# A change to a kernel

A Trainium2 kernel in raw Bass. Each change is traced through the code before it is run; then its result is given, and at the end why.

## The inputs

From the reference program:

~~~python
D_MODEL = 1024
BATCH = 1
SEQ = 256
DEPTH = 1
CHUNK = 64
Q_BLOCK = 128
EPS = 1e-6
SB_HEADS = 8
SB_HEAD_DIM = 64
SB_WIDTH = SB_HEADS * SB_HEAD_DIM
MLA_HEADS = 8
MLA_NOPE_DIM = 64
MLA_ROPE_DIM = 32
MLA_QK_DIM = MLA_NOPE_DIM + MLA_ROPE_DIM
MLA_V_DIM = 64
MLA_Q_LORA = 384
MLA_KV_LORA = 256
MLA_WIDTH = MLA_HEADS * MLA_V_DIM
ROPE_THETA = 10000.0
IN_COLS = (SB_WIDTH, SB_WIDTH, SB_WIDTH,
           MLA_Q_LORA, MLA_KV_LORA, MLA_ROPE_DIM,
           D_MODEL, D_MODEL)
IN_WIDTH = sum(IN_COLS)
IN_SPLITS = tuple(int(c) for c in np.cumsum(IN_COLS)[:-1])
N_EXPERTS = 32
TOP_K = 4
D_FF = 1024
SWIGLU_LIMIT = 7.0
SWIGLU_ALPHA = 1.702
EXPERT_BLOCK = 256
kernel_name = "hybrid_stickbreak_mla_moe_block"
_drawn_inputs = setup_inputs
def setup_inputs(seed: int = 0) -> dict:
    key = jax.random.key(seed)
    ks = jax.random.split(key, 22)
    def dense(k, shape, fan_in):
        return jax.random.normal(k, shape, jnp.float32) * (fan_in ** -0.5)
    def gain(k, shape):
        return 1.0 + 0.05 * jax.random.normal(k, shape, jnp.float32)
    def small(k, shape):
        return 0.01 * jax.random.normal(k, shape, jnp.float32)
    offsets = jax.random.randint(ks[1], (BATCH, 1), 0, 1024, dtype=jnp.int32)
    positions = jnp.arange(SEQ, dtype=jnp.int32)[None, :] + offsets
    return {
        "x": jax.random.normal(ks[0], (BATCH, SEQ, D_MODEL), jnp.float32),
        "positions": positions,
        "g_mix": gain(ks[2], (DEPTH, D_MODEL)),
        "w_in": dense(ks[3], (DEPTH, D_MODEL, IN_WIDTH), D_MODEL),
        "g_cq": gain(ks[4], (DEPTH, MLA_Q_LORA)),
        "w_uq": dense(ks[5], (DEPTH, MLA_Q_LORA, MLA_HEADS * MLA_QK_DIM), MLA_Q_LORA),
        "g_ckv": gain(ks[6], (DEPTH, MLA_KV_LORA)),
        "w_ukv": dense(ks[7], (DEPTH, MLA_KV_LORA, MLA_HEADS * (MLA_NOPE_DIM + MLA_V_DIM)), MLA_KV_LORA),
        "g_qnorm": gain(ks[8], (DEPTH, MLA_QK_DIM)),
        "g_knorm": gain(ks[9], (DEPTH, MLA_QK_DIM)),
        "w_o_sb": dense(ks[10], (DEPTH, SB_WIDTH, D_MODEL), SB_WIDTH),
        "w_o_mla": dense(ks[11], (DEPTH, MLA_WIDTH, D_MODEL), MLA_WIDTH),
        "w_out": dense(ks[12], (DEPTH, D_MODEL, D_MODEL), D_MODEL),
        "g_ffn": gain(ks[13], (DEPTH, D_MODEL)),
        "w_router": dense(ks[14], (DEPTH, D_MODEL, N_EXPERTS), D_MODEL),
        "b_router": small(ks[15], (DEPTH, N_EXPERTS)),
        "w_up": dense(ks[16], (DEPTH, N_EXPERTS, D_MODEL, 2 * D_FF), D_MODEL),
        "b_up": small(ks[17], (DEPTH, N_EXPERTS, 2 * D_FF)),
        "w_down": dense(ks[18], (DEPTH, N_EXPERTS, D_FF, D_MODEL), D_FF),
        "b_down": small(ks[19], (DEPTH, N_EXPERTS, D_MODEL)),
    }
def setup_inputs(seed=0):
    import zlib
    import numpy as np
    out = dict(_drawn_inputs(seed))
    spreads = {}
    factors = {'g_qnorm': 3.212, 'g_knorm': 3.319, 'b_up': 8.0, 'b_down': 8.0}
    for name, (base, spread) in spreads.items():
        noise = np.random.default_rng([zlib.crc32(name.encode()), seed]).standard_normal(out[name].shape)
        drawn = base * np.exp(spread * noise) if base else spread * noise
        out[name] = __import__('jax').numpy.asarray(drawn.astype(out[name].dtype))
    for name, factor in factors.items():
        out[name] = (out[name] * factor).astype(out[name].dtype)
    return out
~~~

## The kernel

This version passes the check below. Parts that the changes do not touch are left out, as marked.

~~~python
from contextlib import ExitStack
import math
import numpy as np
from concourse import mybir
from concourse.bass import ds
ALU = mybir.AluOpType
ACT = mybir.ActivationFunctionType
AX = mybir.AxisListType
F32 = mybir.dt.float32
F32R = mybir.dt.float32r
I32 = mybir.dt.int32
P = 128
D = 1024
KD = D // P
SEQ = 256
NT = SEQ // P
EPS = 1e-6
HEADS = 8
DH = 64
SBW = HEADS * DH
ROPE = 32
HALF = ROPE // 2
DQK = DH + ROPE
CQ, CKV = 384, 256
QT, KVT = CQ // P, CKV // P
THETA = 10000.0
CHUNK = 64
TOPK = 4
NE = 32
FF = 1024
LIMIT = 7.0
ALPHA = 1.702
NEG = -1.0e30
C_Q, C_K, C_V = 0, SBW, 2 * SBW
C_CQ = 3 * SBW
C_CKV = C_CQ + CQ
C_KR = C_CKV + CKV
C_GA = C_KR + ROPE
C_GB = C_GA + D
SLOTS = 12
RAW = 6
HI_AT, HI_RING = RAW, 4
X_LO = 10
ROUTER_AT = 11
SLOT = 2048
PER_EXPERT = 12
CAP = 64
COLS = 64
ROUNDS = SEQ // CAP
MAX_EXTRA = SEQ * TOPK // CAP
RING = 6
STAGE = 2
BIG_RANK = 3.0e38
TWO_PI_1 = 6.28125
TWO_PI_2 = float(np.float32(0.0019350051879882812))
TWO_PI_3 = float(2 * math.pi - TWO_PI_1 - TWO_PI_2)
ROUNDER = 12582912.0
def plan_chunks():
    return ([("lat", i) for i in range(3)] + [("uq", i) for i in range(2)] + [("ukv", 0)]
            + [("qkv", i) for i in range(6)] + [("gate", i) for i in range(8)] + [("bup", 0)]
            + [("osb", 0), ("omla", 0), ("osb", 1), ("omla", 1)]
            + [("wout", i) for i in range(4)])
def encoder_block(nc, x, positions, g_mix, w_in, g_cq, w_uq, g_ckv, w_ukv, g_qnorm, g_knorm, w_o_sb,
                  w_o_mla, w_out, g_ffn, w_router, b_router, w_up, b_up, w_down, b_down, out):
    chunks = plan_chunks()
    NCH = len(chunks)
    number = {c: n for n, c in enumerate(chunks)}
    split = [c for c in chunks if c[0] not in ("uq", "ukv", "bup")]
# ... lines 69 to 71 left out
    def sb(name, shape, dt=F32, stack=ctx):
        return stack.enter_context(nc.sbuf_tensor(name, shape, dt))
    def sem(name):
        return ctx.enter_context(nc.semaphore(name))
# ... lines 76 to 80 left out
        q.hi, q.lo = sem(tag + "_w_hi"), sem(tag + "_w_lo")
# ... lines 82 to 92 left out
    with ctx:
        ps = ctx.enter_context(nc.psum_tensor("ps", [P, 8, 512], F32))
# ... lines 95 to 97 left out
        slot = [sb(f"slot{s}", [P, SLOT]) for s in range(SLOTS)]
        ident = sb("ident", [P, P])
        ones = sb("ones", [P, P])
        before = sb("before", [P, P])
        xin = sb("xin", [P, NT, D])
# ... lines 103 to 116 left out
        def sa(name, shape, dt=F32):
            return sb(name, shape, dt, att)
# ... lines 119 to 132 left out
        stay = sa("stay", [P, 2, 384])
        prob = sa("prob", [P, 2, 384])
        probT = sa("probT", [P, 2, 384])
        neg_from = sa("neg_from", [P, P])
        neg_ones = sa("neg_ones", [P, P])
        cap_mask = sa("cap_mask", [P, 384])
        row_lo = sa("row_lo", [P, P])
        col_hi = sa("col_hi", [P, P])
        gains = sa("gains", [KD + QT + KVT, P])
        gT = sa("gT", [P, KD + QT + KVT])
        gq_bc = sa("gq_bc", [P, DQK])
        gk_bc = sa("gk_bc", [P, DQK])
        inv_freq = sa("inv_freq", [P, HALF])
        pos_i = sa("pos_i", [P, NT], I32)
        pos_f = sa("pos_f", [P, NT])
        ang = sa("ang", [P, NT, HALF])
        turns = sa("turns", [P, 2, NT, HALF])
        red = sa("red", [P, 2, NT, HALF])
        cs = sa("cs", [P, 2, NT, HALF])
        kr = sa("kr", [P, NT, ROPE])
        krr = sa("krr", [P, NT, ROPE])
        st = sa("st", [P, 160])
        lg = sa("lg", [P, NT, NE + 4])
        marked = sa("marked", [P, NT, NE + 4])
        top = sa("top", [P, NT, 8])
        key = sa("key", [P, NT, 8])
        chosen = sa("chosen", [P, NT, NE])
        expl = sa("expl", [P, NT, NE])
        k_mla = hn[:, :, 0:HEADS * DQK].rearrange("p t (h d) -> p t h d", h=HEADS)
        gates_flat = gates[:, :, :, :].rearrange("p k a s -> p (k a) s")
        cT, sqT = gates_flat[:, 0:5, :], gates_flat[:, 5:10, :]
        g_ffn_bc = kv[:, 0, :, :].rearrange("p h d -> p (h d)")
        h2T = gates_flat[:, 0:KD, :]
        att.close()
        w_hi = sb("w_hi", [P, RING, SLOT], F32R)
        hTs = sb("hTs", [P, KD, 2, COLS], F32R)
        actT = sb("actT", [P, 8, 2, COLS], F32R)
        gu_sb = sb("gu_sb", [P, 2, 1024])
        y_sb = sb("y_sb", [P, D])
        pick = sb("pick", [P, NT, COLS])
        put = sb("put", [P, NT, 2, COLS])
        putT = sb("putT", [P, SEQ])
        u = sb("u", [P, 2, 4, COLS])
        gated = sb("gated", [P, 4, COLS])
        sig = sb("sig", [P, 4, COLS])
        act32 = sb("act32", [P, 4, COLS])
        gate_wT = sb("gate_wT", [NE, SEQ])
        more = sb("more", [1, 3, (ROUNDS - 1) * NE])
        codes = sb("codes", [1, 2, (ROUNDS - 1) * NE])
        found = sb("found", [1, (ROUNDS - 1) * NE])
        loaded = [sem(f"slot{s}_loaded") for s in range(SLOTS)]
        x_in = [sem(f"x_in{t}") for t in range(NT)]
        gains_in, small_in, gffn_in, out_done = sem("gains_in"), sem("small_in"), sem("gffn_in"), sem("out_done")
        consts = sem("consts")
# ... lines 187 to 211 left out
        main = visit_semaphores("v", 0)
# ... lines 213 to 229 left out
            def view(k, n):
                return t[:, 0:k * n].rearrange("p (k n) -> p k n", k=k)
# ... lines 232 to 252 left out
        def chunk_parts(c):
            dst, _ = chunk(c)
            _, k, n = dst.shape
            return (k, n, slot[number[c] % RAW][:, 0:k * n], slot_lo[HI_AT + split_number[c] % HI_RING][:, 0:k * n],
                    slot_lo[number[c] % RAW][:, 0:k * n])
        FILL_X = 0
        FILL_LAT = 4
        FILL_UP = 7
        FILL_QKV = 15
        FILL_GATE = 21
        FILL_BUP = 29
        FILL_MIX = 30
        FILL_OUT = 38
        FILL_H2 = 42
        FILL_LOGIT = 46
        FILL_RANK = 47
        def last_fill(c):
            name, i = c
            return {"lat": FILL_LAT + i, "uq": FILL_UP + 2 * i + 1, "ukv": FILL_UP + 7, "qkv": FILL_QKV + i,
                    "gate": FILL_GATE + i, "bup": FILL_BUP, "osb": FILL_MIX + 4 * i + 3,
                    "omla": FILL_MIX + 4 * i + 3, "wout": FILL_OUT + i, "router": FILL_LOGIT,
                    }[name]
        def bank(n):
            return ps[:, n if n < FILL_LAT else n % 2, :]
        def up_piece(m):
            b = bank(FILL_UP + m)
            if m < 4:
                i, t = m // 2, m % 2
                return (q_mla[:, t, 4 * i:4 * i + 4, :], b[:, 0:384].rearrange("p (h d) -> p h d", h=4),
                        inv[:, 2 + t:3 + t])
            t, i = (m - 4) // 2, m % 2
            return (kv[:, t, 4 * i:4 * i + 4, :], b.rearrange("p (h d) -> p h d", h=4), inv[:, 4 + t:5 + t])
        PASSES = ("a", "b", "d")
        def expert_slot(kind, k, last=False):
            j = 4 * PASSES.index("a" if last else kind) + k
            return (NCH + j) % RAW if j < RAW else j
        def load_chunk(sp, kind, k, e, s, signal):
            dst = slot[s][:, :].rearrange("p (k n) -> p k n", k=2)
            if kind == "d":
                src = w_downv[e, :, 2 * k:2 * k + 2, :]
            else:
                c0 = 1024 * (kind == "b")
                src = w_upv[e, :, 2 * k:2 * k + 2, c0:c0 + 1024]
            sp.dma_start(dst, src).then_inc(signal, 16)
        def split_hi(act, q, s, n, at, arrived, times):
            act.wait_ge(arrived, 16 * times)
            free(act, q.w_used, n - RING + 1, q.spare * RING)
            act.activation(w_hi[:, at, :], slot[s][:, :], ACT.Copy).then_inc(q.hi, 1)
        def split_lo(dve, q, s, n, at, arrived, times):
            dve.wait_ge(arrived, 16 * times)
            dve.wait_ge(q.hi, n + 1)
            dve.tensor_tensor(slot_lo[s][:, :], slot[s][:, :], w_hi[:, at, :].bitcast(F32),
                              ALU.subtract).then_inc(q.lo, 1)
        def free(eng, s, n, spare):
            if isinstance(n, int) and n + spare <= 0:
                return
            eng.wait_ge(s, n + spare)
        def gather(pe, q, v, puts):
            pe.wait_ge(q.pick, v + 1)
            free(pe, q.ht_hi, v, q.spare)
            free(pe, q.ht_lo, v, q.spare)
            free(pe, q.putT, puts, q.spare)
            for k in range(KD):
                for t in range(NT):
                    mm = pe.matmul(ps[:, 2, COLS * k:COLS * k + COLS], hn[:, t, P * k:P * k + P], pick[:, t, :],
                                   start=t == 0, stop=t == NT - 1)
            mm.then_inc(q.gathered, 1)
        def product(pe, q, kind, v, first, at, pn, last=False):
# ... lines 321 to 342 left out
        def turn_up(pe, q, half, v, pn):
            pe.wait_ge(q.p_read, pn + 1 + q.spare)
            free(pe, q.u, 2 * v + half, q.spare)
            for g in range(2):
                for j in range(4):
                    c0 = 2 * P * j + g
                    o = COLS * (4 * g + j)
                    mm = pe.matmul(ps[:, 3, o:o + COLS], gu_sb[:, half, c0:c0 + 2 * P - 1:2], fold[:, :],
                                   start=True, stop=True)
            mm.then_inc(q.gu_turned, 1)
        def turn_put(pe, q, v, gathers):
            pe.wait_ge(q.put, v + 1)
            pe.wait_ge(q.ht_hi, gathers + q.spare)
            pe.wait_ge(q.ht_lo, gathers + q.spare)
            free(pe, q.putT, v, q.spare)
            for t in range(NT):
                mm = pe.transpose(ps[:, 2, P * t:P * t + P], put[:, t, :, :].rearrange("p a c -> p (a c)"), ident[:, :])
            mm.then_inc(q.put_turned, 1)
        def add_visit(pe, q, v, pn, each=None):
            pe.wait_ge(q.p_read, pn + 1 + q.spare)
            pe.wait_ge(q.putT, v + 1 + q.spare)
            for t in range(NT):
                for b in range(2):
                    mm = pe.matmul(ps[:, 4 + 2 * t + b, :], putT[:, P * t:P * t + P], y_sb[:, 512 * b:512 * b + 512],
                                   start=False, stop=False, skip_group_check=True)
                    if each is not None:
                        mm.then_inc(each, 1)
            if each is None:
                mm.then_inc(q.summed, 1)
        def copy_up(act, q, half, v, last):
            act.wait_ge(q.w_used, last + q.spare * RING)
            free(act, q.gu_turned, 2 * v + half - 1, 2 * q.spare)
            act.activation(gu_sb[:, half, :], ps[:, 0:2, :].rearrange("p b n -> p (b n)"), ACT.Copy).then_inc(q.p_read, 1)
        def copy_down(act, q, v, last):
            act.wait_ge(q.w_used, last + q.spare * RING)
            free(act, q.summed, v, q.spare)
            act.activation(y_sb[:, :], ps[:, 0:2, :].rearrange("p b n -> p (b n)"), ACT.Copy).then_inc(q.p_read, 1)
        def copy_put(act, q, v):
            act.wait_ge(q.put_turned, v + 1 + q.spare)
            free(act, q.summed, v, q.spare)
            act.activation(putT[:, :], ps[:, 2, 0:SEQ], ACT.Copy).then_inc(q.putT, 1)
        def tokens_hi(act, q, v):
            act.wait_ge(q.gathered, v + 1 + q.spare)
            act.activation(hTs[:, :, 0, :], ps[:, 2, :].rearrange("p (k c) -> p k c", k=KD), ACT.Copy
                           ).then_inc(q.ht_hi, 1)
        def sigmoid(act, q, m):
            act.wait_ge(q.glu, m + 1)
            act.activation(sig[:, :, :], u[:, 0, :, :], ACT.Sigmoid, scale=ALPHA).then_inc(q.sig, 1)
        def act_hi(act, q, half, m):
            act.wait_ge(q.act, m + 1)
            act.activation(actT[:, 4 * half:4 * half + 4, 0, :], act32[:, :, :], ACT.Copy).then_inc(q.act_hi, 1)
        def build_pick(dve, q, v, column):
            free(dve, q.gathered, v, q.spare)
            for t in range(NT):
                ins = dve.tensor_scalar(pick[:, t, :], slot_no[:, 0, :], rank_v[:, t, ds(column, 1)], None, ALU.is_equal)
            ins.then_inc(q.pick, 1)
        def build_put(dve, q, v, column, e):
            free(dve, q.put_turned, v, q.spare)
            for t in range(NT):
                ins = dve.tensor_scalar(put[:, t, :, :], slot_no[:, :, :], rank_v[:, t, ds(column, 1)],
                                        gate_w[:, t, ds(e, 1)], ALU.is_equal, ALU.mult)
            ins.then_inc(q.put, 1)
        def tokens_lo(dve, q, v):
            dve.wait_ge(q.ht_hi, v + 1 + q.spare)
            dve.tensor_tensor(hTs[:, :, 1, :], ps[:, 2, :].rearrange("p (k c) -> p k c", k=KD),
                              hTs[:, :, 0, :].bitcast(F32), ALU.subtract).then_inc(q.ht_lo, 1)
        def gate_up(dve, q, half, m, e):
            dve.wait_ge(q.gu_turned, m + 1 + 2 * q.spare)
            bias = b_upT[:, half, :, :, ds(e, 1)].to_broadcast([P, 2, 4, COLS])
            dve.tensor_tensor(u[:, :, :, :], ps[:, 3, :].rearrange("p (g j c) -> p g j c", g=2, j=4), bias, ALU.add
                              ).then_inc(q.u, 1)
            dve.wait_ge(q.u, m + 1 + q.spare)
            dve.tensor_scalar(u[:, 0, :, :], u[:, 0, :, :], LIMIT, None, ALU.min).then_inc(q.glu, 1)
            dve.tensor_scalar(u[:, 1, :, :], u[:, 1, :, :], LIMIT, -LIMIT, ALU.min, ALU.max).then_inc(q.lin, 1)
            dve.wait_ge(q.glu, m + 1)
            dve.wait_ge(q.lin, m + 1)
            dve.scalar_tensor_tensor(out=gated[:, :, :], in0=u[:, 1, :, :], scalar=1.0, in1=u[:, 0, :, :],
                                     op0=ALU.add, op1=ALU.mult).then_inc(q.gated, 1)
        def times_sigmoid(dve, q, m):
            dve.wait_ge(q.sig, m + 1)
            dve.wait_ge(q.gated, m + 1)
            dve.tensor_tensor(act32[:, :, :], gated[:, :, :], sig[:, :, :], ALU.mult).then_inc(q.act, 1)
        def act_lo(dve, q, half, m):
            dve.wait_ge(q.act_hi, m + 1)
            dve.tensor_tensor(actT[:, 4 * half:4 * half + 4, 1, :], act32[:, :, :],
                              actT[:, 4 * half:4 * half + 4, 0, :].bitcast(F32), ALU.subtract).then_inc(q.act_lo, 1)
        rank_v = rank_in[:, :, :, :].rearrange("p t r e -> p t (r e)")
        PASS_AT = {"a": 0, "b": 4, "d": 8}
        def first_chunk(i, kind):
            if isinstance(i, int) and i == 0:
                return PASS_AT[kind]
            if isinstance(i, int) and i == NE:
                return 12 * NE - 4
            return 12 * i - 4 + PASS_AT[kind]
        def place(i, kind):
            return (PASS_AT[kind] - 4 * (not (isinstance(i, int) and i == 0))
                    - 8 * (isinstance(i, int) and i == NE)) % RING
        def pass_number(i, kind):
            if isinstance(i, int) and i == 0:
                return PASS_AT[kind] // 4
            if isinstance(i, int) and i == NE:
                return 3 * NE - 1
            return 3 * i - 1 + PASS_AT[kind] // 4
        def arrival(i, kind, k):
            last = isinstance(i, int) and i == NE
            s = expert_slot(kind, k, last)
            before_experts = len(range(s, NCH, RAW)) if s < RAW else int(s == ROUTER_AT)
            return s, loaded[s], before_experts + (NE + 1 if last else i if kind == "d" else i + 1)
        def hi(act, i, kind, k):
            s, arrived, times = arrival(i, kind, k)
            split_hi(act, main, s, first_chunk(i, kind) + k, (place(i, kind) + k) % RING, arrived, times)
        def lo(dve, i, kind, k):
            s, arrived, times = arrival(i, kind, k)
            split_lo(dve, main, s, first_chunk(i, kind) + k, (place(i, kind) + k) % RING, arrived, times)
        def main_product(pe, i, kind):
            product(pe, main, kind, i - (kind == "d"), first_chunk(i, kind), place(i, kind), pass_number(i, kind),
                    last=isinstance(i, int) and i == NE)
        def open_sums(pe):
            pe.wait_ge(bdown_in, 16)
            for t in range(NT):
                for b in range(2):
                    mm = pe.matmul(ps[:, 4 + 2 * t + b, :], gate_wT[:, P * t:P * t + P],
                                   y_sb[0:NE, 512 * b:512 * b + 512],
                                   start=True, stop=False, skip_group_check=True)
        def pe_body(pe, i, before2=True):
            main_product(pe, i, "a")
            turn_up(pe, main, 1, i - 1, pass_number(i - 1, "b"))
            if before2:
                add_visit(pe, main, i - 2, pass_number(i - 1, "d"))
            else:
                open_sums(pe)
            main_product(pe, i, "b")
            gather(pe, main, i + 1, i - 1)
            main_product(pe, i, "d")
            turn_up(pe, main, 0, i, pass_number(i, "a"))
            turn_put(pe, main, i - 1, i + 2)
        def act_up_passes(act, i, before2=True):
            if before2:
                hi(act, i, "a", 0)
# ... lines 482 to 497 left out
            copy_up(act, main, 1, i, first_chunk(i, "b") + 4)
        def act_body(act, i, before2=True):
            act_up_passes(act, i, before2)
            tokens_hi(act, main, i + 1)
            hi(act, i, "d", 3)
        def dve_up_passes(dve, i, picks=True, begun=False):
            if not begun:
                lo(dve, i, "a", 0)
# ... lines 506 to 523 left out
        def dve_body(dve, i, begun=False):
            dve_up_passes(dve, i, begun=begun)
            lo(dve, i, "d", 2)
            tokens_lo(dve, main, i + 1)
            lo(dve, i, "d", 3)
        def further(eng, start, body):
            eng.wait_ge(visits_s, 1)
            n = eng.value_load(visit_i[0:1, 2, 0:1], min_val=0, max_val=MAX_EXTRA)
            with eng.If(n > 0):
                start()
                with eng.Fori(0, n) as j:
                    column = eng.value_load(visit_i[0:1, 0, ds(j, 1)], min_val=0, max_val=ROUNDS * NE - 1)
                    e = eng.value_load(visit_i[0:1, 1, ds(j, 1)], min_val=0, max_val=NE - 1)
                    body(j, column, e)
            return n
        block = ctx.enter_context(nc.Block())
        @block.sync
        def _(sp):
            def leave(sp, n):
                if n >= RAW:
                    sp.wait_ge(filled, last_fill(chunks[n - RAW]) + 1)
            def leave_first(sp, kind, k):
                s = expert_slot(kind, k)
                if s < RAW:
                    leave(sp, NCH + 4 * PASSES.index(kind) + k)
                elif s < ROUTER_AT:
                    sp.wait_ge(filled, FILL_OUT + 4)
                else:
                    sp.wait_ge(filled, FILL_LOGIT + 1)
            for t in range(NT):
                sp.dma_start(xin[:, t, :], xv[:, t, :]).then_inc(x_in[t], 16)
            for n, c in enumerate(chunks):
# ... lines 556 to 559 left out
                if n == 3:
                    sp.dma_start(pos_i[:, :], posv, allow_slow_non_contiguous=True).then_inc(small_in, 16)
                    sp.dma_start(gq_bc[:, :], g_qnorm[0, :].partition_broadcast(P)).then_inc(small_in, 16)
                    sp.dma_start(gk_bc[:, :], g_knorm[0, :].partition_broadcast(P)).then_inc(small_in, 16)
# ... lines 564 to 571 left out
            def again_chunk(i, kind, k, before_kind=None):
                sp.wait_ge(main.w_used, first_chunk(i - 1, before_kind or kind) + k + 1)
                s, arrived, _ = arrival(i, kind, k)
                load_chunk(sp, kind, k, i - (kind == "d"), s, arrived)
# ... lines 576 to 588 left out
            def start():
                sp.wait_ge(last_s, 2 * NT)
            def load_again(j, column, e):
                sp.wait_ge(extra.summed, j + extra.spare)
                for kind in PASSES:
                    for k in range(4):
                        load_chunk(sp, kind, k, e, expert_slot(kind, k), again[4 * PASSES.index(kind) + k])
# ... lines 596 to 601 left out
        def _(pool):
            def const(ins):
                const.n += 1
                ins.then_inc(consts, 1)
                pool.wait_ge(consts, const.n)
            const.n = 0
            const(pool.memset(ident[:, :], 0.0))
            const(pool.affine_select(out=ident[:, :], in_=ident[:, :], compare_op=ALU.not_equal, fill=1.0,
                                     base=0, pattern=[[-1, P]], channel_multiplier=1))
            const(pool.memset(ones[:, :], 1.0))
            for i in range(HALF):
                f = float(np.float32(THETA) ** (-np.float32(i) / np.float32(HALF)))
                const(pool.memset(inv_freq[:, i:i + 1], f))
            const(pool.memset(neg_ones[:, :], -1.0))
            const(pool.affine_select(out=before[:, :], in_=ones[:, :], compare_op=ALU.is_gt, fill=0.0,
                                     base=0, pattern=[[1, P]], channel_multiplier=-1))
            const(pool.affine_select(out=neg_from[:, :], in_=neg_ones[:, :], compare_op=ALU.is_ge, fill=0.0,
# ... lines 619 to 632 left out
            const(pool.memset(slot_no[:, :, :], 1.0e6))
            const(pool.iota(slot_no[:, :, 0:CAP], pattern=[[0, 2], [1, CAP]], base=0, channel_multiplier=0,
                            allow_small_or_imprecise_dtypes=True))
            assert const.n == CONSTS, const.n
            for n, c in enumerate(split):
# ... lines 638 to 642 left out
            def link(ins):
                steps[0] += 1
                ins.then_inc(pool_s, 1)
                pool.wait_ge(pool_s, steps[0])
            pool.wait_ge(count_s, 1)
            W = (ROUNDS - 1) * NE
            link(pool.iota(codes[:, 0, :], pattern=[[1, W]], base=NE, channel_multiplier=0,
                           allow_small_or_imprecise_dtypes=True))
            link(pool.iota(codes[:, 1, :], pattern=[[0, ROUNDS - 1], [1, NE]], base=0, channel_multiplier=0,
                           allow_small_or_imprecise_dtypes=True))
            for r in range(1, ROUNDS):
                c = NE * (r - 1)
                last = pool.tensor_scalar(more[:, 0, c:c + NE], count[0:1, :], float(CAP * r), None, ALU.is_gt)
            link(last)
            link(pool.tensor_copy(more[:, 1, :], more[:, 0, :]))
# ... lines 658 to 671 left out
        def _(act):
# ... lines 673 to 677 left out
            def link(ins):
                steps[0] += 1
                ins.then_inc(act_s, 1)
                act.wait_ge(act_s, steps[0])
            def root(i):
                a, b = RMS[i]
                act.wait_ge(recip_s, i + 1)
                act.activation(inv[:, a:b], inv[:, a:b], ACT.Sqrt).then_inc(root_s, 1)
            def weights_hi(n):
                if n >= len(split):
                    return
                c = split[n]
                _, _, raw, w_h, _ = chunk_parts(c)
                act.wait_ge(loaded[number[c] % RAW], 16 * (number[c] // RAW + 1))
                if n >= HI_RING:
                    act.wait_ge(filled, last_fill(split[n - HI_RING]) + 1)
                act.activation(w_h, raw, ACT.Copy).then_inc(w_hi_s, 1)
# ... lines 695 to 760 left out
            for h in range(HEADS):
# ... lines 762 to 765 left out
                act.wait_ge(max_s, h + 1)
                act.activation(prob[:, h % 2, 0:P], ps[:, 5, 0:P], ACT.Exp, scale=DQK ** -0.5,
                               bias=st[:, 36:37], accum_out=st[:, 40:41])
                act.activation(prob[:, h % 2, P:384], ps[:, 5, P:384], ACT.Exp, scale=DQK ** -0.5,
                               bias=st[:, 37:38], accum_out=st[:, 41:42]).then_inc(p_s, 1)
                act.wait_ge(cap_s, h + 1)
# ... lines 772 to 806 left out
            for i in range(4):
                act.wait_ge(x1_s, i + 1)
                for t in range(NT):
                    c = 120 + 4 * t + i
                    last = act.activation(hn[:, t, 256 * i:256 * i + 256], xin[:, t, 256 * i:256 * i + 256],
                                          ACT.Square, accum_out=st[:, c:c + 1])
                last.then_inc(sum_in, 1)
                if i == 0:
                    weights_hi(24)
            root(4)
            for n in (FILL_H2, FILL_H2 + 2):
                act.wait_ge(filled, n + 1)
                k = 2 * (n - FILL_H2)
                act.activation(h2T[:, k:k + 2, :], bank(n).rearrange("p (j s) -> p j s", j=2), ACT.Copy
                               ).then_inc(emptied[0], 1)
            act.wait_ge(filled, FILL_LOGIT + 1)
            hi(act, 0, "a", 0)
            hi(act, 0, "a", 1)
            act.wait_ge(top_s, 1)
            act.activation(expl[:, :, :], expl[:, :, :], ACT.Exp).then_inc(expl_s, 1)
            act.preload_act_table(ACT.Sigmoid)
            for kind, k in (("a", 2), ("a", 3), ("b", 0), ("b", 1)):
                hi(act, 0, kind, k)
            tokens_hi(act, main, 0)
            act.wait_ge(gwt_ps, 1)
            act.activation(gate_wT[:, :], ps[0:NE, 3, 0:SEQ], ACT.Copy).then_inc(wt_s, 1)
            hi(act, 0, "b", 2)
            hi(act, 0, "b", 3)
            copy_up(act, main, 0, 0, first_chunk(0, "a") + 4)
            hi(act, 1, "a", 0)
            hi(act, 1, "a", 1)
            copy_up(act, main, 1, 0, first_chunk(0, "b") + 4)
            tokens_hi(act, main, 1)
            act_body(act, 1, before2=False)
            with act.Fori(2, NE - 1) as i:
                act_body(act, i)
            w, v = NE - 2, NE - 1
            act_up_passes(act, v)
            hi(act, v, "d", 3)
            sigmoid(act, main, 2 * v)
            hi(act, NE, "d", 0)
            hi(act, NE, "d", 1)
            act.wait_ge(main.w_used, first_chunk(v, "d") + 2)
            act_hi(act, main, 0, 2 * v)
            hi(act, NE, "d", 2)
            copy_down(act, main, w, first_chunk(v, "d") + 4)
            copy_put(act, main, w)
            sigmoid(act, main, 2 * v + 1)
            hi(act, NE, "d", 3)
# ... lines 856 to 858 left out
            def start():
                act.sem_inc(extra.p_read, 1)
                act.sem_inc(extra.ht_hi, 1)
                act.sem_inc(extra.putT, 1)
            def visit(j, column, e):
                def hi(kind):
                    for k in range(4):
                        c = 4 * PASSES.index(kind) + k
                        split_hi(act, extra, expert_slot(kind, k), 12 * j + c, c % RING, again[c], j + 1)
# ... lines 868 to 881 left out
        def _(dve):
            steps = [0]
            def link(ins):
                steps[0] += 1
                ins.then_inc(dve_s, 1)
                dve.wait_ge(dve_s, steps[0])
# ... lines 888 to 959 left out
                def trig(a, t):
                    c = cs[:, a, t, :]
                    return c.unsqueeze(1).to_broadcast([P, heads, HALF]) if heads else c
# ... lines 963 to 1008 left out
            def heads_lo(j):
                dve.wait_ge(oe_s, j + 1)
                c = SEQ * (j % 2)
                for a, b in enumerate((4, 7)):
                    ins = dve.tensor_tensor(o_lo[:, a, j, :], ps[:, b, c:c + SEQ], o_hi[:, a, j, :].bitcast(F32),
                                            ALU.subtract)
                ins.then_inc(o_lo_s, 1)
            for h in range(HEADS):
# ... lines 1017 to 1034 left out
                link(dve.reciprocal(st[:, 44:46], st[:, 40:42]))
                dve.tensor_scalar(prob[:, h % 2, 0:P], prob[:, h % 2, 0:P], st[:, 44:45], None, ALU.mult)
                dve.tensor_scalar(prob[:, h % 2, P:384], prob[:, h % 2, P:384], st[:, 45:46], None,
                                  ALU.mult).then_inc(pn_s, 1)
                dve.wait_ge(r_s, h + 1)
# ... lines 1040 to 1043 left out
            def mixed_lo(m):
                dve.wait_ge(mix_hi, m + 1)
                dve.tensor_tensor(x_lo[:, m, :], gates[:, m, 0, :], x_hi[:, m, :].bitcast(F32),
                                  ALU.subtract).then_inc(mix_lo, 1)
# ... lines 1048 to 1090 left out
            for t in range(NT):
                last = dve.match_replace(marked[:, t, :], key[:, t, :], lg[:, t, :], BIG_RANK)
            link(last)
            dve.tensor_scalar(chosen[:, :, :], marked[:, :, 0:NE], BIG_RANK, None, ALU.is_ge).then_inc(chosen_s, 1)
            for t in range(NT):
                last = dve.tensor_scalar(expl[:, t, :], lg[:, t, 0:NE], top[:, t, 0:1], None, ALU.subtract)
            last.then_inc(top_s, 1)
            dve.wait_ge(chosen_s, 1)
            lo(dve, 0, "a", 0)
            n = FILL_RANK
            dve.wait_ge(filled, n + 1)
            pos = bank(n)[:, 0:NT * NE].rearrange("p (t e) -> p t e", t=NT)
            link(dve.scalar_tensor_tensor(out=rank_in[:, :, 0, :], in0=pos, scalar=1.0, in1=chosen[:, :, :],
                                          op0=ALU.add, op1=ALU.mult))
            link(dve.tensor_scalar(rank_in[:, :, 0, :], rank_in[:, :, 0, :], -1.0, None, ALU.add))
            build_pick(dve, main, 0, 0)
            for r in range(1, ROUNDS):
                dve.tensor_scalar(rank_in[:, :, r, :], rank_in[:, :, 0, :], -CAP * r, None, ALU.add)
            dve.tensor_copy(count[:, :], bank(n)[:, NT * NE:NT * NE + NE]).then_inc(count_s, 1)
            lo(dve, 0, "a", 1)
            dve.wait_ge(expl_s, 1)
            link(dve.tensor_tensor(expl[:, :, :], expl[:, :, :], chosen[:, :, :], ALU.mult))
            link(dve.tensor_reduce(st[:, 132:134], expl[:, :, :], AX.X, ALU.add))
            link(dve.reciprocal(st[:, 134:136], st[:, 132:134]))
            for t in range(NT):
                last = dve.tensor_scalar(gate_w[:, t, :], expl[:, t, :], st[:, 134 + t:135 + t], None, ALU.mult)
            last.then_inc(gw_s, 1)
            dve.wait_ge(gw_s, 1)
            lo(dve, 0, "a", 2)
            lo(dve, 0, "a", 3)
            tokens_lo(dve, main, 0)
            lo(dve, 0, "b", 0)
            build_pick(dve, main, 1, 1)
            for k in range(1, 4):
                lo(dve, 0, "b", k)
            lo(dve, 1, "a", 0)
            tokens_lo(dve, main, 1)
            lo(dve, 1, "a", 1)
            dve_body(dve, 1, begun=True)
            with dve.Fori(2, NE - 1) as i:
                dve_body(dve, i)
            v = NE - 1
            dve_up_passes(dve, v, picks=False)
            gate_up(dve, main, 0, 2 * v, v)
            lo(dve, v, "d", 2)
            times_sigmoid(dve, main, 2 * v)
            lo(dve, v, "d", 3)
            lo(dve, NE, "d", 0)
            act_lo(dve, main, 0, 2 * v)
            lo(dve, NE, "d", 1)
            lo(dve, NE, "d", 2)
            build_put(dve, main, v, v, v)
# ... lines 1143 to 1146 left out
            def start():
                dve.sem_inc(extra.ht_lo, 1)
                dve.sem_inc(extra.u, 1)
            def visit(j, column, e):
                def lo(kind):
                    for k in range(4):
                        c = 4 * PASSES.index(kind) + k
                        split_lo(dve, extra, expert_slot(kind, k), 12 * j + c, c % RING, again[c], j + 1)
                build_pick(dve, extra, j, column)
                tokens_lo(dve, extra, j)
                lo("a")
                lo("b")
# ... lines 1159 to 1170 left out
                    xs = xin[:, t, 512 * b:512 * b + 512]
                    dve.tensor_tensor(xs, xs, ps[:, 4 + 2 * t + b, :], ALU.add).then_inc(out_s, 1)
        @block.tensor
        def _(pe):
            def fill(n):
                if n >= 2:
                    pe.wait_ge(emptied[n % 2], n // 2)
            def weights(c):
                if c in number:
                    pe.wait_ge(loaded[number[c] % RAW], 16 * (number[c] // RAW + 1))
                else:
                    pe.wait_ge(loaded[ROUTER_AT], 16)
                return chunk(c)[0]
            def weights_parts(c):
                pe.wait_ge(w_hi_s, split_number[c] + 1)
                k, n, _, w_h, w_l = chunk_parts(c)
                return tuple(w.rearrange("p (k n) -> p k n", k=k) for w in (w_h, w_l))
            def lo_part(c):
                pe.wait_ge(w_lo_s, split_number[c] + 1)
            def keep_warm(n):
                for _ in range(n):
                    pe.matmul(ps[:, 7, 128:128 + P], ident[:, :], ones[:, :], start=True, stop=True,
                              skip_group_check=True)
            pe.wait_ge(consts, 3)
            keep_warm(WARM[0])
            pe.wait_ge(gains_in, 16 * 3)
            pe.transpose(ps[:, 7, 0:KD + QT + KVT], gains[:, :], ident[0:KD + QT + KVT, 0:KD + QT + KVT]
                         ).then_inc(gt_ps, 1)
            pe.wait_ge(xhat_s, NT)
            for n in range(4):
                for i in range(2):
                    for t in range(NT):
                        k = 2 * n + i
                        mm = pe.transpose(bank(n)[:, SEQ * i + P * t:SEQ * i + P * t + P], hn[:, t, P * k:P * k + P],
                                          ident[:, :])
                mm.then_inc(filled, 1)
            for b in range(2):
                pe.wait_ge(emptied[b], 2)
            keep_warm(WARM[1])
            def turned(out, c, w, c0, x, ks):
                terms = [(0, 0, k) for k in ks] + [(0, 1, k) for k in ks] + [(1, 0, k) for k in ks]
                for i, (wp, xp, k) in enumerate(terms):
                    if i == 2 * len(ks):
                        lo_part(c)
                    mm = pe.matmul(out, w[wp][:, k, c0:c0 + P], x[xp][:, k, :], start=i == 0,
                                   stop=i == len(terms) - 1)
                return mm
            def upright(out, c, w, cols, x, t, ready=None):
                terms = [(0, 0, k) for k in range(KD)] + [(0, 1, k) for k in range(KD)] + [
                    (1, 0, k) for k in range(KD)]
                for i, (wp, xp, k) in enumerate(terms):
                    if i == 2 * KD:
                        lo_part(c)
                    if ready is not None and i < 2 * KD:
                        pe.wait_ge(ready[xp], k + 1)
                    mm = pe.matmul(out, x[xp][:, k, P * t:P * t + P], w[wp][:, k, cols], start=i == 0,
                                   stop=i == len(terms) - 1)
                return mm
            x_parts = (x_hi, x_lo)
            for i in range(3):
# ... lines 1231 to 1244 left out
            for c, (j0, j1) in enumerate(((0, QT), (QT, QT + KVT))):
                for t in range(NT):
                    for j in range(j0, j1):
                        mm = pe.matmul(ps[:, 7, 2 * c + t:2 * c + t + 1], sqT[:, j, P * t:P * t + P], ones[:, 0:1],
                                       start=j == j0, stop=j == j1 - 1)
            mm.then_inc(lat_ss, 1)
# ... lines 1251 to 1282 left out
            for h in range(HEADS):
                if h >= 4:
                    pe.wait_ge(turn_e[h % 4], 1)
                for a, src in enumerate((q_mla, k_mla)):
                    for t in range(NT):
                        c = SEQ * a + P * t
                        mm = pe.transpose(ps[0:DQK, TURN[h % 4], c:c + P], src[:, t, h, :], ident[:, :])
                mm.then_inc(turn_s, 1)
            for b in range(4):
# ... lines 1292 to 1294 left out
            for h in range(HEADS):
# ... lines 1296 to 1299 left out
                for t, c in ((0, 0), (1, SEQ)):
                    mm = pe.matmul(zb[:, c:c + SEQ - P * t], kT[r:r + DH, j, P * t:P * t + P],
                                   qT[r:r + DH, j, P * t:SEQ], start=t == 0, stop=t == 1, skip_group_check=True)
                mm.then_inc(z_s, 1)
                if h:
                    pe.wait_ge(p_s, h)
                for t, c in ((0, 0), (1, P)):
                    pe.matmul(ps[:, 5, c:c + P * (t + 1)], qkT[0:DQK, h, 0, P * t:P * t + P],
                              qkT[0:DQK, h, 1, 0:P * (t + 1)], start=True, stop=False, skip_group_check=True)
                    mm = pe.matmul(ps[:, 5, c + P * t:c + P * t + P], row_lo[:, :], col_hi[:, :],
                                   start=False, stop=True, skip_group_check=True)
                mm.then_inc(s_s, 1)
                n = FILL_GATE + h
# ... lines 1313 to 1317 left out
                e = stick[:, h % 2, :]
                pe.matmul(zb[:, 0:SEQ], neg_from[:, :], e[:, 0:SEQ], start=False, stop=False, skip_group_check=True)
                pe.matmul(zb[:, P:SEQ], neg_ones[:, :], e[:, SEQ:384], start=False, stop=False, skip_group_check=True)
                pe.matmul(zb[:, SEQ:384], neg_from[:, :], e[:, SEQ:384], start=False, stop=True,
                          skip_group_check=True).then_inc(r_s, 1)
                pe.wait_ge(pn_s, h + 1)
                if h:
                    pe.wait_ge(pte_s, h)
                for c in range(3):
                    mm = pe.transpose(ps[:, 6, P * (0, 1, 2)[c]:P * c + P], prob[:, h % 2, P * c:P * c + P], ident[:, :])
                mm.then_inc(pt_s, 1)
                mm = turned(bank(n)[:, SEQ:2 * SEQ], gate, w, P, x_parts, range(KD))
# ... lines 1330 to 1334 left out
                for sem_in, sem_out, b, a, val in ((a_s, av_s, 4, stay, lambda t: v_sb[:, t, DH * h:DH * h + DH]),
                                                   (pte_s, mv_s, 7, probT, lambda t: kv[:, t, h, DH:2 * DH])):
                    pe.wait_ge(sem_in, h + 1)
                    pe.matmul(ps[r:r + DH, b, c:c + SEQ], val(0), a[:, h % 2, 0:SEQ], start=True, stop=False,
                              skip_group_check=True)
                    pe.matmul(ps[r:r + DH, b, c + P:c + SEQ], val(1), a[:, h % 2, SEQ:384], start=False, stop=True,
                              skip_group_check=True).then_inc(sem_out, 1)
            n = FILL_BUP
            fill(n)
            w = weights(("bup", 0))
            for i in range(16):
                half, g, j = i // 8, i // 4 % 2, i % 4
                c0 = 2 * P * (4 * half + j) + g
                mm = pe.transpose(bank(n)[:, NE * i:NE * i + NE], w[:, c0:c0 + 2 * P - 1:2], ident[0:NE, 0:NE])
            mm.then_inc(filled, 1)
            pe.wait_ge(oe_s, 4)
# ... lines 1351 to 1359 left out
            for i in range(4):
# ... lines 1361 to 1367 left out
                mm.then_inc(filled, 1)
            keep_warm(WARM[2])
            for m in range(4):
                if m % 2 == 0:
# ... lines 1372 to 1374 left out
                for i in range(2):
                    for t in range(NT):
                        k = 2 * m + i
                        mm = pe.transpose(bank(n)[:, SEQ * i + P * t:SEQ * i + P * t + P], hn[:, t, P * k:P * k + P],
                                          ident[:, :])
                mm.then_inc(filled, 1)
            n = FILL_LOGIT
# ... lines 1382 to 1388 left out
            mm.then_inc(filled, 1)
            keep_warm(WARM[3])
            n = FILL_RANK
            fill(n)
            pe.wait_ge(chosen_s, 1)
            for c, terms in enumerate((((before, 0),), ((ones, 0), (before, 1)), ((ones, 0), (ones, 1)))):
                for i, (mat, t) in enumerate(terms):
                    mm = pe.matmul(bank(n)[:, NE * c:NE * c + NE], mat[:, :], chosen[:, t, :], start=i == 0,
                                   stop=i == len(terms) - 1)
            mm.then_inc(filled, 1)
            keep_warm(WARM[4])
            gather(pe, main, 0, 0)
            pe.wait_ge(gw_s, 1)
            for t in range(NT):
                mm = pe.transpose(ps[0:NE, 3, P * t:P * t + P], gate_w[:, t, :], ident[:, :])
            mm.then_inc(gwt_ps, 1)
            pe.wait_ge(count_s, 1)
# ... lines 1406 to 1421 left out
            turn_up(pe, main, 1, v, pass_number(v, "b"))
            add_visit(pe, main, w, pass_number(v, "d"))
            turn_put(pe, main, v, NE)
            main_product(pe, NE, "d")
            add_visit(pe, main, v, pass_number(NE, "d"), last_s)
            def start():
                pe.sem_inc(extra.w_used, RING)
                pe.sem_inc(extra.gathered, 1)
                pe.sem_inc(extra.gu_turned, 2)
                pe.sem_inc(extra.put_turned, 1)
                pe.sem_inc(extra.summed, 1)
            def visit(j, column, e):
                gather(pe, extra, j, j)
                product(pe, extra, "a", j, 12 * j, 0, 3 * j)
                turn_up(pe, extra, 0, j, 3 * j)
                product(pe, extra, "b", j, 12 * j + 4, 4 % RING, 3 * j + 1)
                turn_up(pe, extra, 1, j, 3 * j + 1)
                product(pe, extra, "d", j, 12 * j + 8, 8 % RING, 3 * j + 2)
                turn_put(pe, extra, j, j + 1)
                add_visit(pe, extra, j, 3 * j + 2)
            further(pe, start, visit)
WARM = (20, 8, 22, 8, 8)
TURN = (2, 3, 5, 6)
CONSTS = 34
RMS = ((0, 2), (2, 6), (6, 22), (22, 38), (38, 40))
_INS = ['x', 'positions', 'g_mix', 'w_in', 'g_cq', 'w_uq', 'g_ckv', 'w_ukv', 'g_qnorm', 'g_knorm', 'w_o_sb',
        'w_o_mla', 'w_out', 'g_ffn', 'w_router', 'b_router', 'w_up', 'b_up', 'w_down', 'b_down']
def kernel(**inputs):
    import numpy as _np
    import concourse.bacc as _bacc
    from concourse import mybir as _mybir
    from concourse.bass_utils import run_bass_kernel_spmd as _run
    nc = _bacc.Bacc("TRN2", target_bir_lowering=False, num_devices=1)
    arrays, args = {}, []
    for name in _INS:
        a = _np.ascontiguousarray(inputs[name])
        arrays[f"in_{name}_dram"] = a
        args.append(nc.dram_tensor(f"in_{name}_dram", a.shape, _mybir.dt.from_np(a.dtype), kind="ExternalInput").ap())
    args.append(nc.dram_tensor("out_0_dram", inputs["x"].shape, F32, kind="ExternalOutput").ap())
    encoder_block(nc, *args)
    r = _run(nc, [arrays], core_ids=[0])
    return r.results[0]["out_0_dram"]
~~~

## The check

Each version is built for the chip and then run in the instruction-level simulator with its race detector on. The run must end, and the outputs must be finite and agree with the reference within bounds. A version can fail by a data race, a semaphore race, a deadlock, NaN or inf, wrong values, a read of memory that it has not written, or a refusal by the build. The simulator fills memory that was never written with NaN and refuses most reads of bytes that still belong to an earlier tile.

## Change 1, to the kernel above

~~~diff
--- before.py
+++ after.py
@@ -44,7 +44,7 @@
 ROUTER_AT = 11
 SLOT = 2048
 PER_EXPERT = 12
-CAP = 64
+CAP = 32
 COLS = 64
 ROUNDS = SEQ // CAP
 MAX_EXTRA = SEQ * TOPK // CAP
@@ -153,15 +153,15 @@
         krr = sa("krr", [P, NT, ROPE])
         st = sa("st", [P, 160])
         lg = sa("lg", [P, NT, NE + 4])
-        marked = sa("marked", [P, NT, NE + 4])
         top = sa("top", [P, NT, 8])
         key = sa("key", [P, NT, 8])
         chosen = sa("chosen", [P, NT, NE])
-        expl = sa("expl", [P, NT, NE])
         k_mla = hn[:, :, 0:HEADS * DQK].rearrange("p t (h d) -> p t h d", h=HEADS)
         gates_flat = gates[:, :, :, :].rearrange("p k a s -> p (k a) s")
         cT, sqT = gates_flat[:, 0:5, :], gates_flat[:, 5:10, :]
         g_ffn_bc = kv[:, 0, :, :].rearrange("p h d -> p (h d)")
+        marked = prob[:, 0, 0:NT * (NE + 4)].rearrange("p (t e) -> p t e", t=NT)
+        expl = prob[:, 1, 0:NT * NE].rearrange("p (t e) -> p t e", t=NT)
         h2T = gates_flat[:, 0:KD, :]
         att.close()
         w_hi = sb("w_hi", [P, RING, SLOT], F32R)
@@ -825,13 +825,13 @@
             act.wait_ge(top_s, 1)
             act.activation(expl[:, :, :], expl[:, :, :], ACT.Exp).then_inc(expl_s, 1)
             act.preload_act_table(ACT.Sigmoid)
-            for kind, k in (("a", 2), ("a", 3), ("b", 0), ("b", 1)):
-                hi(act, 0, kind, k)
+            hi(act, 0, "a", 2)
+            hi(act, 0, "a", 3)
             tokens_hi(act, main, 0)
             act.wait_ge(gwt_ps, 1)
             act.activation(gate_wT[:, :], ps[0:NE, 3, 0:SEQ], ACT.Copy).then_inc(wt_s, 1)
-            hi(act, 0, "b", 2)
-            hi(act, 0, "b", 3)
+            for k in range(4):
+                hi(act, 0, "b", k)
             copy_up(act, main, 0, 0, first_chunk(0, "a") + 4)
             hi(act, 1, "a", 0)
             hi(act, 1, "a", 1)
@@ -1116,9 +1116,9 @@
                 last = dve.tensor_scalar(gate_w[:, t, :], expl[:, t, :], st[:, 134 + t:135 + t], None, ALU.mult)
             last.then_inc(gw_s, 1)
             dve.wait_ge(gw_s, 1)
+            tokens_lo(dve, main, 0)
             lo(dve, 0, "a", 2)
             lo(dve, 0, "a", 3)
-            tokens_lo(dve, main, 0)
             lo(dve, 0, "b", 0)
             build_pick(dve, main, 1, 1)
             for k in range(1, 4):
@@ -1189,7 +1189,7 @@
                 pe.wait_ge(w_lo_s, split_number[c] + 1)
             def keep_warm(n):
                 for _ in range(n):
-                    pe.matmul(ps[:, 7, 128:128 + P], ident[:, :], ones[:, :], start=True, stop=True,
+                    pe.matmul(ps[:, 6, 0:P], ident[:, :], ones[:, :], start=True, stop=True,
                               skip_group_check=True)
             pe.wait_ge(consts, 3)
             keep_warm(WARM[0])
@@ -1204,9 +1204,9 @@
                         mm = pe.transpose(bank(n)[:, SEQ * i + P * t:SEQ * i + P * t + P], hn[:, t, P * k:P * k + P],
                                           ident[:, :])
                 mm.then_inc(filled, 1)
+            keep_warm(WARM[1])
             for b in range(2):
                 pe.wait_ge(emptied[b], 2)
-            keep_warm(WARM[1])
             def turned(out, c, w, c0, x, ks):
                 terms = [(0, 0, k) for k in ks] + [(0, 1, k) for k in ks] + [(1, 0, k) for k in ks]
                 for i, (wp, xp, k) in enumerate(terms):
@@ -1440,7 +1440,7 @@
                 turn_put(pe, extra, j, j + 1)
                 add_visit(pe, extra, j, 3 * j + 2)
             further(pe, start, visit)
-WARM = (20, 8, 22, 8, 8)
+WARM = (16, 20, 20, 7, 7)
 TURN = (2, 3, 5, 6)
 CONSTS = 34
 RMS = ((0, 2), (2, 6), (6, 22), (22, 38), (38, 40))
~~~

### Trace

1. The hunks, in order.
 - `CAP` goes 64 to 32. `ROUNDS` goes 4 to 8 and `MAX_EXTRA` 16 to 32. The round buffers `rank_in`, `more`, `codes`, `found` follow, and so does the filled part of `slot_no`.
 - `marked` and `expl` lose their own tensors and become views of `prob[:, 0, 0:72]` and `prob[:, 1, 0:64]`.
 - ACT: `tokens_hi(0)` and the `gate_wT` copy move ahead of all four `b` splits.
 - DVE: `tokens_lo(0)` moves ahead of `lo(a,2)` and `lo(a,3)`.
 - `keep_warm` writes bank 6 columns 0:128 instead of bank 7 columns 128:256.
 - `keep_warm(WARM[1])` moves ahead of the `emptied` waits, and the `WARM` counts change.

2. Does CAP 32 lose or duplicate a token? Slots 0..31 of `slot_no` get the iota and slots 32..63 keep 1.0e6. A token with rank 31 matches column 31 in round 0. Rank 32 matches nothing in round 0, and in round 1 it is 32-32 = 0. Rank 255 is 31 in round 7. An unchosen token is -1 in round 0 and -1-32r later, so it never matches. Columns 32..63 of `pick` are zero, so the gathered columns are zeros and finite; `put` is zero there too, so their expert output adds nothing. This closes.

3. Are the extra-visit bounds large enough? An expert with c tokens needs ceil(c/32)-1 extra visits, at most c/32. The total is at most 1024/32 = 32 = `MAX_EXTRA`. The column maximum is `ROUNDS * NE - 1` = 255. W is 7*32 = 224, and `codes[:, 0]` with base 32 runs 32..255, which are the flattened columns of rounds 1..7. The expert code pattern `[0, ROUNDS - 1], [1, NE]` has 224 entries. `more` is filled for r = 1..7 at c = 0..192. The compaction lines and the shape of `visit_i` are left out.

4. The mean load is 1024/32 = 32 tokens per expert, so many experts now exceed CAP and the `Fori` really runs. Do its counts hold?
 - `start` on PE seeds `w_used` 6, `gathered` 1, `gu_turned` 2, `put_turned` 1, `summed` 1. ACT seeds `p_read`, `ht_hi`, `putT`. DVE seeds `ht_lo`, `u`.
 - With spare 1, visit j = 0: `build_pick` waits `gathered` >= 1, met. `gather` waits `pick` 1, `ht_hi` 1, `ht_lo` 1, `putT` 1, all met.
 - `split_hi` with n = 0 waits `w_used` >= -5+6 = 1, met; n = 6 waits 7, the first extra chunk used.
 - `copy_up` half 0 of visit j waits `gu_turned` >= 2j+1, which is the count after half 0 of visit j-1.
 - `add_visit` waits `p_read` >= 3j+2+1+1, the third copy of visit j plus the seed.
 - SP reloads after `summed` >= j+1, thus after the previous visit ended.
 - For j = 31 the same forms hold; 12j+c mod 6 equals c mod 6, so ring slots stay aligned. The body of `visit` is partly left out, but the printed counts close.

5. Which accesses touch the memory of `marked` and `expl`? The order on DVE is `match_replace` into `marked`, `link(last)`, then `chosen` reads it. All 36 columns per t are written first. `expl` is written by DVE, `top_s` is incremented, ACT waits `top_s` and applies Exp, and DVE waits `expl_s` before the multiply. The view shapes are [P,2,36] and [P,2,32], within 384 columns. The last attention readers of `prob` are the PE transposes for heads 6 and 7. PE later increments `filled` for mix, out, H2 and logits, and the marking follows the logits. Old bytes are safe.

6. `att.close()` lets later tensors reuse this space. Can `w_hi` or another hit `expl` while it lives? Offsets from the start of the area: `w_hi` 0..49152, `hTs` ..53248, `actT` ..57344, `gu_sb` ..65536, `y_sb` ..69632, `pick` ..70144, `put` ..71168, `putT` ..72192, `u` ..74240, `gated` ..75264, `sig` ..76288, `act32` ..77312, `gate_wT` ..78336, `more` ..81024, `codes` ..82816, `found` ..83712. While `expl` lives, ACT writes `w_hi` 0..3 and `hTs`, DVE writes `pick`, and Pool writes `codes`, `more` and `found` after `count_s`, which precedes the `expl` multiply. An overlap with these needs `prob` to begin below 53248, near 68 KiB, or roughly between 76.5 and 82 KiB. The tensors before `prob`, except `stay`, are in left-out lines 119 to 132. The large names used there (`gates`, `kv`, `q_mla`, `v_sb`, `qkT`, `x_hi`, `qT`, `kT`) make the first range unlikely; the others cannot be excluded. This stays a real risk, not a finding.

7. Space. `rank_in` grows by 2*4*32*4 = 1024 bytes. `marked` and `expl` free 288+256 = 544. `more`, `codes`, `found` grow 3072 bytes, but in the area after `att.close()`. `visit_i` may grow a little. The attention peak rises by about 0.8 KiB. The total cannot be formed from the printed lines.

8. ACT order. The split order stays a0..a3, b0..b3, so `q.hi` still counts n+1. `tokens_hi(0)` needs `gathered` 1; PE's `gather` needs `pick` 1, which DVE gives before any moved line. Then `gwt_ps` needs `gw_s`, which needs `expl_s`, given earlier by ACT. b2 is n = 6 and waits `w_used` >= 1, that is product a chunk 0, whose hi, lo and tokens all come earlier. Does DVE block? `lo(a,1)` needs `hi` 2, issued before `top_s`. `tokens_lo` needs `ht_hi` 1, given after hi a3 and before ACT waits `gwt_ps`. No cycle appears; `product` is partly left out.

9. Bank 3: ACT copies `ps[0:NE, 3, 0:SEQ]` into `gate_wT` before `copy_up`, and `turn_up` waits `p_read`. The Trainium skill's PSUM page calls ScalarE a strict FIFO, so that wait covers the read.

10. Bank 6 under `keep_warm`. WARM[0] and WARM[1] run before any printed bank 6 use; `gT` is read from bank 7, so moving WARM[1] ahead of `emptied` collides with neither it nor banks 0..3. Before WARM[2], could ACT or DVE still read bank 6? The last content is `probT` of head 7, and PE waits `pte_s` >= 8 before its value matmuls, which closes it. WARM[3] and WARM[4] precede `open_sums`, whose `start=True` overwrites bank 6. The skill's PSUM page says `first_mm` clears the whole bank, and no printed sum is open there then.

11. Operands: `ident` and `ones` are ready at `consts` >= 3 (memset, select, memset). The constant count stays 34, since `CAP` adds no instruction and `HALF` is unchanged.

12. Weighing. No printed line gives a certain fault. The riskiest new access is `expl` inside `prob`, closed by `top_s` and `expl_s` for its users, with the address overlap to `codes` and `more` open. Behind that come the growth of about 0.8 KiB and the newly exercised extra visits, whose printed counts match. The forecast is a pass.

Verdict before the run: it passes the check (chance of passing: 71 in 100).

### Result

The version passed the check.

## Why change 1 passed

A near version failed with a data race:

~~~text
PsumBankConflict: PSUM bank conflict (core 0): PE WRITE(ps) and the earlier Activation READ(ps) both use PSUM bank 7, partitions 0-31, and nothing orders them: the earlier instruction is Activation instruction #7 and engine PE is only synchronized with Activation instructions through #6.
Prior Instruction I-978 : ACT Activation wait:S[gains_turned]>=1 out=[dt.float32@gT_set:[[13, 128], [1, 13]]] in=[dt.float32@ps_set+3584:[[4096, 128], [1, 13]], 0, 1, 0] func=ActivationFunctionType.Copy  update:S[gains_ready]++1
[cut]
~~~

From that version to this one:

~~~diff
--- before.py
+++ after.py
@@ -1190,5 +1190,5 @@
             def keep_warm(n):
                 for _ in range(n):
-                    pe.matmul(ps[:, 7, 128:128 + P], ident[:, :], ones[:, :], start=True, stop=True,
+                    pe.matmul(ps[:, 6, 0:P], ident[:, :], ones[:, :], start=True, stop=True,
                               skip_group_check=True)
             pe.wait_ge(consts, 3)
@@ -1441,5 +1441,5 @@
                 add_visit(pe, extra, j, 3 * j + 2)
             further(pe, start, visit)
-WARM = (14, 16, 20, 7, 7)
+WARM = (16, 20, 20, 7, 7)
 TURN = (2, 3, 5, 6)
 CONSTS = 34
~~~

The weak place is the moved `keep_warm(WARM[1])`. PE turns the gains into `ps[:, 7, 0:KD + QT + KVT]`, and ACT copies those 13 columns into `gT`. The warm-up matmuls now run before `pe.wait_ge(emptied[b], 2)`, and no printed wait before them covers that copy. They stay safe because `keep_warm` writes `ps[:, 6, 0:P]`, a bank with no reader at that point in the printed lines.

The near version has the same early position but writes `ps[:, 7, 128:128 + P]`. Its message names the reader: I-978, Activation instruction #7, `out=[dt.float32@gT_set...]`, PSUM bank 7, with PE synchronised only through #6. The PE write is not identified; it is likely the first matmul of `keep_warm(WARM[1])`. Disjoint columns do not help. The rule comes from the message, and the Trainium skill's PSUM page agrees: guard by bank and quadrant, not by address.

In the original kernel bank 7 was protected by the `emptied` waits standing first; their increments are left out, so that they follow the `gT` copy is likely, not shown. The two larger `WARM` counts order nothing. Later bank 6 warm-ups follow the value matmuls' wait on `pte_s`, and precede `open_sums`.

On a chip. No chip run of this version is shown, and a pass in the simulator leaves that open.

The trace in hindsight. The forecast was right. Step 10 decided it: it saw `gT` read from bank 7 and the warm-up in bank 6.

Step 6 is false where it says the danger lies "roughly between 76.5 and 82 KiB" for where `prob` begins. `expl` sits 1536 to 1792 bytes into `prob`, and `more`, `codes` and `found` span 78336 to 83712, so the start must lie between 76544 and 82176, about 74.75 to 80.25 KiB. The "near 68 KiB" for `pick` is off as well: `pick` spans 69632 to 70144, so the start must lie between 67840 and 68608, 66.25 to 67 KiB.

Step 12 named `expl` as the riskiest access and did not mention bank 6. The run settles for the checker the open overlap in step 6, the space in step 7 and the partly hidden visits in step 4. Steps 3, 4, 6, 7 and 8 rested partly on left-out lines; the "unlikely" in step 6 was a guess.

To carry over. When filler matmuls move ahead of a wait, list every other engine's access to their PSUM bank that the wait had covered, and compare by bank and quadrant, since disjoint columns do not separate them.
